# A change to a kernel

A Trainium2 kernel in raw Bass. Each change is traced through the code before it is run; then its result is given, and at the end why.

## The inputs

From the reference program:

~~~python
D_MODEL = 1024
BATCH = 1
SEQ = 512
DEPTH = 1
CHUNK = 64
EPS = 1e-6
ADA_PARTS = 6
M_HEADS = 4
M_HEAD_DIM = 256
M_WIDTH = M_HEADS * M_HEAD_DIM
CONV_WIDTH = 4
F_BIAS_LO = 3.0
F_BIAS_HI = 6.0
D_HEADS = 4
D_QK_DIM = 128
D_V_DIM = 2 * D_QK_DIM
D_QK_WIDTH = D_HEADS * 2 * D_QK_DIM
D_V_WIDTH = D_HEADS * D_V_DIM
Q_BLOCK = 128
IN_WIDTH = 2 * M_WIDTH + M_WIDTH + M_WIDTH + 2 * M_HEADS + 2 * D_QK_WIDTH + D_V_WIDTH + 2 * D_MODEL
P_HEADS = 8
N_KEYS = 128
N_EXPERTS = N_KEYS * N_KEYS
P_TOPK = 16
P_QUERY_DIM = 256
P_HALF = P_QUERY_DIM // 2
P_TOKEN_BLOCK = 128
kernel_name = "hybrid_mlstm_diffattn_peer_block"
_drawn_inputs = setup_inputs
def setup_inputs(seed: int = 0) -> dict:
    key = jax.random.key(seed)
    ks = jax.random.split(key, 26)
    f32 = jnp.float32
    def nrm(k, shape, scale):
        return jax.random.normal(k, shape, f32) * scale
    def gain(k, width):
        return 1.0 + nrm(k, (DEPTH, width), 0.05)
    f_bias = jnp.linspace(F_BIAS_LO, F_BIAS_HI, M_HEADS, dtype=f32)
    b_if = jnp.concatenate([nrm(ks[9], (DEPTH, M_HEADS), 0.1),
                            f_bias + nrm(ks[10], (DEPTH, M_HEADS), 0.1)], axis=-1)
    return {
        "x": nrm(ks[0], (BATCH, SEQ, D_MODEL), 1.0),
        "c": nrm(ks[1], (BATCH, D_MODEL), 1.0),
        "w_ada": nrm(ks[2], (DEPTH, D_MODEL, ADA_PARTS * D_MODEL), 0.5 * D_MODEL ** -0.5),
        "b_ada": nrm(ks[3], (DEPTH, ADA_PARTS * D_MODEL), 0.01),
        "g_pre_mix": gain(ks[4], D_MODEL),
        "g_post_mix": gain(ks[5], D_MODEL),
        "g_pre_ffn": gain(ks[6], D_MODEL),
        "g_post_ffn": gain(ks[7], D_MODEL),
        "w_in": nrm(ks[8], (DEPTH, D_MODEL, IN_WIDTH), D_MODEL ** -0.5),
        "b_if": b_if,
        "conv_w": nrm(ks[11], (DEPTH, CONV_WIDTH, 2 * M_WIDTH), CONV_WIDTH ** -0.5),
        "conv_b": nrm(ks[12], (DEPTH, 2 * M_WIDTH), 0.01),
        "m_head_gain": gain(ks[13], M_WIDTH),
        "lam_q1": nrm(ks[14], (DEPTH, D_QK_DIM), 0.1),
        "lam_k1": nrm(ks[15], (DEPTH, D_QK_DIM), 0.1),
        "lam_q2": nrm(ks[16], (DEPTH, D_QK_DIM), 0.1),
        "lam_k2": nrm(ks[17], (DEPTH, D_QK_DIM), 0.1),
        "d_head_gain": gain(ks[18], D_V_WIDTH),
        "w_br_m": nrm(ks[19], (DEPTH, M_WIDTH, D_MODEL), M_WIDTH ** -0.5),
        "w_br_d": nrm(ks[20], (DEPTH, D_V_WIDTH, D_MODEL), D_V_WIDTH ** -0.5),
        "w_out": nrm(ks[21], (DEPTH, D_MODEL, D_MODEL), D_MODEL ** -0.5),
        "w_query": nrm(ks[22], (DEPTH, D_MODEL, P_HEADS * P_QUERY_DIM), D_MODEL ** -0.5),
        "sub_keys": nrm(ks[23], (DEPTH, P_HEADS, 2, N_KEYS, P_HALF), P_HALF ** -0.5),
        "expert_u": nrm(ks[24], (DEPTH, N_EXPERTS, D_MODEL), D_MODEL ** -0.5),
        "expert_v": nrm(ks[25], (DEPTH, N_EXPERTS, D_MODEL), (P_HEADS * P_TOPK) ** -0.5),
    }
def setup_inputs(seed=0):
    import zlib
    import numpy as np
    out = dict(_drawn_inputs(seed))
    spreads = {}
    factors = {'g_post_ffn': 4.135, 'conv_b': 7.845}
    for name, (base, spread) in spreads.items():
        noise = np.random.default_rng([zlib.crc32(name.encode()), seed]).standard_normal(out[name].shape)
        drawn = base * np.exp(spread * noise) if base else spread * noise
        out[name] = jnp.asarray(drawn.astype(out[name].dtype))
    for name, factor in factors.items():
        out[name] = (out[name] * factor).astype(out[name].dtype)
    return out
~~~

## The kernel

This version passes the check below. Parts that the changes do not touch are left out, as marked.

~~~python
import math
from contextlib import ExitStack
import numpy as np
import concourse.bass as bass
from concourse import mybir
F32 = mybir.dt.float32
F32R = mybir.dt.float32r
U32 = mybir.dt.uint32
ALU = mybir.AluOpType
ACT = mybir.ActivationFunctionType
AX_X = mybir.AxisListType.X
P = 128
D = 1024
T = 512
KD = D // P
NT = T // P
EPS = 1e-6
HEADS = 4
DH = 256
# ... lines 20 to 22 left out
PH = 8
NK = 128
TOPK = 16
HALVES = 2
GC = 256
# ... lines 28 to 34 left out
def wait(eng, sem, value):
    if isinstance(value, int) and value <= 0:
        return
    eng.wait_ge(sem, value)
# ... lines 39 to 53 left out
class Alloc:
    sems = []
    def __init__(self, nc, tag):
        self.nc, self.tag, self.stack = nc, tag, ExitStack()
# ... lines 58 to 62 left out
    def sb(self, name, shape, dt=F32):
        return self.stack.enter_context(self.nc.sbuf_tensor(f"{self.tag}_{name}", shape, dt))
    def ps(self, name, shape, dt=F32):
        return self.stack.enter_context(self.nc.psum_tensor(f"{self.tag}_{name}", shape, dt))
    def sem(self, name):
        Alloc.sems.append(self.nc.alloc_semaphore(f"{self.tag}_{name}"))
        return Alloc.sems[-1]
    def block(self):
        return self.stack.enter_context(self.nc.Block())
def recycle_semaphores(nc, keep):
    nc.clear_and_free_semaphores([sem for sem in Alloc.sems if sem not in keep])
# ... lines 74 to 79 left out
def ada_columns(eng_sum, w_cols, silu_c, acc, step_done, count0, late=None):
    for k in range(KD):
        if late is not None and k == KD // 2:
            eng_sum.wait_ge(late, 16)
# ... lines 84 to 90 left out
def head_block(nc, con, slots, A, x_src, hi, lo):
# ... lines 92 to 94 left out
    with Alloc(nc, "head") as al:
# ... lines 96 to 101 left out
        acc = [al.sb(f"acc{i}", [P, GC]) for i in range(2)]
        row = [al.sb(f"row{i}", [1, GC]) for i in range(2)]
        x = al.sb("x", [P, NT, D])
        junk = al.sb("junk", [P, D])
# ... lines 106 to 111 left out
        rows_in, rows_b_in, consts, cols_ready, silu_ready = map(
            al.sem, ("rows_in", "rows_b_in", "consts", "cols_ready", "silu_ready"))
        a_turned, b_turned = al.sem("a_turned"), al.sem("b_turned")
        landed = [al.sem(f"landed{i}") for i in range(groups)]
        late = [al.sem(f"late{i}") for i in range(2)]
        x_in = [al.sem(f"x_in{i}") for i in range(NT)]
        acc_step, row_done, row_kept, summed_up, ada_done, scale_done, lam_in, lam_prod, lam_sum, lam_exp, lam_done = map(
            al.sem, ("acc_step", "row_done", "row_kept", "summed_up", "ada_done", "scale_done", "lam_in", "lam_prod", "lam_sum",
                     "lam_exp", "lam_done"))
        summed, meaned, powed, normed, act_normed, turned, modded, hi_done, lo_done, w_hi, w_lo = map(
            al.sem, ("summed", "meaned", "powed", "normed", "act_normed", "turned", "modded", "hi_done", "lo_done",
                     "w_hi", "w_lo"))
        block = al.block()
        def rows(eng, dst, r, src, n, sem):
            eng.dma_start(dst[r:r + n, :], src.rearrange("(r p) -> r p", p=P)).then_inc(sem, 16)
        @block.sync
        def _(sp):
# ... lines 129 to 146 left out
            for half, sems in enumerate(([landed[g] for g in PAIRS_OF[LAST]], late)):
                ks = slice(half * KD // 2, (half + 1) * KD // 2)
                for g, sem in zip(PAIRS_OF[LAST], sems):
                    sp.dma_start(raw[:, g, ks], w_ada_of(g)[:, ks]).then_inc(sem, 16)
# ... lines 151 to 169 left out
        def _(pe):
# ... lines 171 to 173 left out
            def dots(i):
# ... lines 175 to 177 left out
                for k in range(KD):
                    if g == PAIRS_OF[LAST][0] and k == KD // 2:
                        pe.wait_ge(late[0], 16)
# ... lines 181 to 240 left out
        def _(act):
            rows(act, rows_b, R_CONVW, A["conv_w"][0].rearrange("w c -> (w c)"), 64, rows_b_in)
            rows(act, rows_b, R_MGAIN, A["m_head_gain"][0], 8, rows_b_in)
            rows(act, rows_b, R_DGAIN, A["d_head_gain"][0], 8, rows_b_in)
# ... lines 245 to 257 left out
            for t in range(NT):
# ... lines 259 to 263 left out
                act.activation(junk[:], x[:, t], ACT.Square, accum_out=ss[:, t:t + 1]).then_inc(summed, 1)
# ... lines 265 to 289 left out
        def _(dve):
# ... lines 291 to 294 left out
            dve.tensor_scalar(ms[:], ss[:], 1.0 / D, EPS, ALU.mult, ALU.add).then_inc(meaned, 1)
# ... lines 296 to 306 left out
            def sums(p):
# ... lines 308 to 311 left out
                ada_columns(dve, raw[:, g], con.silu_c, acc[p % 2][:], acc_step, KD * (p - 1),
                            late[1] if p == LAST else None)
            def scales(p):
                dve.wait_ge(summed_up, p + 1)
                for at in (2 * p, KD + 2 * p):
                    dve.tensor_tensor(con.ada[:, at:at + 2], ps_ada[:, at:at + 2], con.cols_a[:, at:at + 2],
# ... lines 318 to 350 left out
class Slots:
    def __init__(self, al):
        self.whi = self.wlo = None
        self.raw = [al.sb(f"raw{i}", [P, KD, GC]) for i in range(2)]
        self.landed = [al.sem(f"landed{i}") for i in range(2)]
        self.loads = 0
    def rounded(self, al):
        self.whi, self.wlo = [[al.sb(f"{n}{i}", [P, KD, GC], F32R) for i in range(2)] for n in ("whi", "wlo")]
def project_block(nc, tag, slots, sections, make, ada=None, following=None, before=1, parts=False, begun=(), begun_k=0, closing=None,
                  between=None, third_here=False, third_next=False):
    with Alloc(nc, tag) as al:
# ... lines 362 to 366 left out
        part_hi, part_lo = al.sem("part_hi"), al.sem("part_lo")
        w_hi, w_lo, units = al.sem("w_hi"), al.sem("w_lo"), al.sem("units")
        freed = [al.sem(f"freed{i}") for i in range(4)]
        al.freed, al.banks = freed, bank
        empty_vector, empty_scalar = make(al)
        if ada:
            con, A, ada0, from_group, to_group = ada
            w_ada = A["w_ada"]
            ada_w, acc = al.sb("ada_w", [P, KD, GC]), [al.sb(f"ada_acc{i}", [P, GC]) for i in range(2)]
            ps_ada = al.ps("ps_ada", [P, 512])
            ada_in, acc_step, summed_up, ada_done = map(al.sem, ("ada_in", "acc_step", "summed_up", "ada_done"))
        plan, g0, u0 = [], 0, 0
        for kind, groups, load, operand in sections:
            per = {"T": 2, "N": 4}[kind]
            plan.append((kind, groups, load, operand, g0, u0, per))
# ... lines 382 to 430 left out
        def _(pe):
            def ada_sums(n, s):
                pe.wait_ge(acc_step, KD * (n + 1))
                for m in range(2):
                    mm = pe.matmul(ps_ada[:, bass.ds(2 * n + m, 1)],
                                   acc[s][:, m * P:(m + 1) * P], con.ones[:, 0:1], start=True, stop=True)
# ... lines 437 to 481 left out
        def view(eng):
            for sec, (kind, groups, load, operand, gb, ub, per) in enumerate(plan):
                for it in pairs(eng, groups // 2, True, sec == len(plan) - 1):
                    for s in range(2):
# ... lines 486 to 498 left out
                        if ada and from_group <= gb < to_group and eng is nc.vector:
# ... lines 500 to 502 left out
                            ada_columns(eng, ada_w, con.silu_c, acc[s][:], acc_step, KD * n)
# ... lines 504 to 544 left out
class Aside:
    GROUPS, UNITS = 4, 8
    def __init__(self, al, slots, load, hT, dst, bank):
        self.slots, self.load, self.hT, self.dst, self.bank = slots, load, hT, dst, bank
        self.base = 16 * slots.loads
        slots.loads += self.GROUPS // 2
        self.whi, self.wlo = slots.whi, slots.wlo
        self.hi_done, self.lo_done, self.unit_done, self.unit_kept = map(
            al.sem, ("aside_hi_done", "aside_lo_done", "unit_done", "unit_kept"))
# ... lines 554 to 584 left out
def mlstm_inputs_block(nc, con, slots, A, hT, qk, v, out_gate, gates, begun):
# ... lines 586 to 588 left out
    def load_gates(sp):
        sp.wait_ge(g["zeroed"], 1)
        for at, col in ROWS_OF:
            sp.dma_start(g["raw"][:, :, at:at + HEADS],
# ... lines 593 to 603 left out
    def make(al):
        acc = [al.sb(f"acc{i}", [P, T]) for i in range(2)]
        conv, silu_done = al.sem("conv"), al.sem("silu_done")
# ... lines 607 to 609 left out
        for n in ("zeroed", "landed", "cut", "done"):
            g[n] = al.sem(f"gate_{n}")
        def vector(dve, units_of, units):
# ... lines 613 to 616 left out
            for sec, it, s, c, u, bank, freed in units_of:
# ... lines 618 to 625 left out
                if sec == 0:
                    ch = 4 * it + 2 * s + c
                    wait(dve, silu_done, ch - 1)
                    dve.tensor_scalar(acc[c][:], bank[:], con.cols_b[:, bass.ds(R_CONVW + 48 + ch, 1)],
                                      con.cols_a[:, bass.ds(R_CONVB + ch, 1)], ALU.mult, ALU.add).then_inc(conv, 1)
                    for j in range(1, CONV):
                        dve.wait_ge(conv, 3 * ch + j)
                        op = dve.scalar_tensor_tensor(
                            out=acc[c][:, j:], in0=bank[:, 0:T - j],
                            scalar=con.cols_b[:, bass.ds(R_CONVW + 16 * (3 - j) + ch, 1)],
                            in1=acc[c][:, j:], op0=ALU.mult, op1=ALU.add)
# ... lines 637 to 640 left out
        def scalar(act, units_of, units):
            for sec, it, s, c, u, bank, freed in units_of:
                if sec == 0:
                    act.wait_ge(freed, it + 1)
                    act.activation(qk[:, bass.ds(4 * it + 2 * s + c, 1), :], acc[c][:].rearrange("p (a t) -> p a t", a=1),
# ... lines 646 to 656 left out
def mlstm_block(nc, con, slots, load, hT, sg, following, qk, v, out_gate, pre, y_hi, y_lo):
# ... lines 658 to 668 left out
    with Alloc(nc, "mlstm") as al:
# ... lines 670 to 677 left out
        cell, junk = al.sb("cell", [P, NT, DH]), al.sb("junk", [P, DH])
# ... lines 679 to 684 left out
        gb_kept = al.sem("gb_kept")
        ps_n = [al.ps(f"ps_n{i}", [P, T]) for i in range(NT)]
        (act_pre, dve_pre, ones_done, cols_t, col_done, floor_done, gb_done, ex_done, ee_done, mask_done, s_done,
         pt_done, pv_done, den_done, cell_done, ss_done, ms_done, pow_done, y_done, tr_done, tmp_done, hi_done,
         lo_done) = map(al.sem, (
# ... lines 690 to 697 left out
        def _(act):
# ... lines 699 to 713 left out
            for n in range(N + LATE):
# ... lines 715 to 719 left out
                for h in behind(n, 1):
                    for j in range(NT):
                        act.wait_ge(cell_done, NT * h + j + 1)
                        wait(act, ss_done, NT * h + j)
                        act.activation(junk[:], cell[:, j], ACT.Square, accum_out=ss[:, j:j + 1]).then_inc(ss_done, 1)
# ... lines 725 to 800 left out
        def _(dve):
# ... lines 802 to 833 left out
            def cells(h):
                dve.wait_ge(floor_done, 1)
                dve.wait_ge(pv_done, NT * (h + 1))
                for j in range(NT):
                    dve.tensor_tensor(pos[:, j:j + 1], ps_n[j][:, DH:DH + 1], floor[:, j, h:h + 1],
                                      ALU.max).then_inc(den_done, 1)
                dve.wait_ge(den_done, 9 * h + 4)
                for j in range(NT):
                    dve.scalar_tensor_tensor(out=den[:, j:j + 1], in0=ps_n[j][:, DH:DH + 1], scalar=-1.0,
                                             in1=pos[:, j:j + 1], op0=ALU.mult, op1=ALU.max).then_inc(den_done, 1)
                dve.wait_ge(den_done, 9 * h + 8)
                dve.reciprocal(rden[:], den[:]).then_inc(den_done, 1)
                dve.wait_ge(den_done, 9 * h + 9)
                wait(dve, y_done, NT * h)
                for j in range(NT):
                    dve.tensor_scalar(cell[:, j], ps_n[j][:, 0:DH], rden[:, j:j + 1], None,
                                      ALU.mult).then_inc(cell_done, 1)
            exponents(0)
            for n in range(N + LATE):
# ... lines 853 to 878 left out
                for h in behind(n, 0):
                    cells(h)
    return ps_s
def gated_branch_block(nc, tag, slots, load, y, sg, merged, following, begun, m_hl=None, ada=None, closing=None):
# ... lines 883 to 891 left out
    def make(al):
        prod = [al.sb(f"prod{i}", [P, T]) for i in range(2)]
        added, m_hi_done, m_lo_done, sig_done = map(al.sem, ("added", "m_hi_done", "m_lo_done", "sig_done"))
# ... lines 895 to 939 left out
def attention_block(nc, con, slots, load, hT, sg, following, qk, v, y_hi, y_lo):
# ... lines 941 to 950 left out
    with Alloc(nc, "attn") as al:
# ... lines 952 to 955 left out
        junk = al.sb("junk", [P, DH])
# ... lines 957 to 962 left out
        (s_done, masked, max_done, nb_done, p_done, rs_done, w_done, p1_done, a_done, at_done, awt_done, o_done,
         ss_done, ms_done, pow_done, y_done, tr_done, hi_done, lo_done) = map(al.sem, (
# ... lines 965 to 1021 left out
        def _(act):
            def norm(n):
# ... lines 1024 to 1032 left out
                act.activation(junk[:], ps_o[n % 2], ACT.Square, accum_out=ss[n % 2][:]).then_inc(ss_done, 1)
# ... lines 1034 to 1112 left out
def finish_block(nc, con, slots, A, m_hl, y, x, late_w, x_src, x1, kept_rows, hi, lo, begun):
# ... lines 1114 to 1117 left out
    w_hi_of, w_lo_of = [[own[0], own[1], late[0], late[1]] for own, late in zip((slots.whi, slots.wlo), late_w)]
    cols = lambda g: slice(g * GC, (g + 1) * GC)
    tokens = lambda t: slice(t * P, (t + 1) * P)
    with Alloc(nc, "fin") as al:
# ... lines 1122 to 1124 left out
        row_a, row_b = al.sb("row_a", [P, D]), al.sb("row_b", [P, D])
        h1 = al.sb("h1", [P, D])
# ... lines 1127 to 1130 left out
        h = [con.late[:, :, i * P:(i + 1) * P] for i in range(2)]
# ... lines 1132 to 1135 left out
        freed, x_in = [al.sem(f"freed{i}") for i in range(4)], [al.sem(f"x_in{i}") for i in range(NT)]
        (w_hi, w_lo, units, sq_done, diag_done, spread, row_done, sum_done, ms_done, pow_done, x1_done, ss2_done,
         turner_done, turned, modded, high_done, low_done, back, h0_kept, stored) = map(al.sem, (
# ... lines 1139 to 1141 left out
        cut_hi, cut_lo = al.sem("cut_hi"), al.sem("cut_lo")
        PIECES = [slice(k, k + 2) for k in range(0, KD, 2)]
# ... lines 1144 to 1146 left out
        def _(sp):
# ... lines 1148 to 1158 left out
            sp.dma_start(kept_rows[0], row_b[:]).then_inc(stored, 16)
            sp.wait_ge(h0_kept, 4)
            sp.dma_start(kept_rows[1], h1[:]).then_inc(stored, 16)
# ... lines 1162 to 1235 left out
        def _(act):
# ... lines 1237 to 1242 left out
            def keep_row(n):
                act.wait_ge(spread, n + 1)
                row = row_a if n < 2 else row_b
# ... lines 1246 to 1251 left out
            def square_tile(t):
                act.wait_ge(x1_done, t + 1)
                wait(act, ss2_done, t)
                junk = h1 if t < NT - 1 else row_a
                act.activation(junk[:], x[:, t], ACT.Square, accum_out=ss2[:, t:t + 1]).then_inc(ss2_done, 1)
# ... lines 1257 to 1268 left out
            for n, ks in enumerate(PIECES):
                act.activation(w_hi_of[1][:, ks], raw[1][:, ks],
                               ACT.Copy).then_inc(cut_hi if n < len(PIECES) - 1 else w_hi, 1)
# ... lines 1272 to 1293 left out
            for half in range(2):
                keep_h(h1, 1, half)
# ... lines 1296 to 1298 left out
        def _(dve):
# ... lines 1300 to 1315 left out
            def mean(kind, t):
# ... lines 1317 to 1323 left out
                dve.tensor_scalar(ms[kind][:, t:t + 1], src[:, t:t + 1], 1.0 / D, EPS, ALU.mult,
# ... lines 1325 to 1346 left out
            for n, ks in enumerate(PIECES):
                dve.wait_ge(*((cut_hi, n + 1) if n < len(PIECES) - 1 else (w_hi, 1)))
                dve.tensor_tensor(w_lo_of[1][:, ks], raw[1][:, ks], as_f32(w_hi_of[1][:, ks]),
                                  ALU.subtract).then_inc(cut_lo if n < len(PIECES) - 1 else w_lo, 1)
# ... lines 1351 to 1378 left out
class Consts:
    def __init__(self, al):
        self.ident, self.ones = al.sb("ident", [P, P]), al.sb("ones", [P, P])
        self.iota, self.pow_half = al.sb("iota", [P, P]), al.sb("pow_half", [P, 8])
        self.cols_a, self.cols_b = al.sb("cols_a", [P, NROWS_A]), al.sb("cols_b", [P, NROWS_B])
        self.silu_c, self.ada = al.sb("silu_c", [P, KD]), al.sb("ada", [P, 48])
        self.lam_cols, self.lam = al.sb("lam_cols", [P, 4]), al.sb("lam", [P, 1])
        self.gate_bias = al.sb("gate_bias", [HEADS, 2])
        self.scale_a, self.scale_b = al.sb("scale_a", [P, KD]), al.sb("scale_b", [P, KD])
        self.h0 = al.sb("h0", [P, D])
        self.sel = self.h0[0:HEADS, 0:HEADS * P].rearrange("q (h c) -> q h c", h=HEADS)
        self.late = al.sb("late", [P, KD, TD])
        self.gate_a, self.gate_b = al.sb("gate_a", [P, KD]), al.sb("gate_b", [P, KD])
def mixer(nc, con, slots, A, hT, x1, kept_rows, begun):
# ... lines 1393 to 1422 left out
    with Alloc(nc, "fin_y") as af:
        y, x_rows = af.sb("y", [P, NT, D]), af.sb("x", [P, NT, D])
        late_w = [[af.sb(f"late_{n}{i}", [P, KD, GC], F32R) for i in range(2)] for n in ("whi", "wlo")]
        af.sb("m", [P, 2 * KD, T])
        return finish_block(nc, con, slots, A, m_hl, y, x_rows, late_w, x, x1, kept_rows, *hT, begun_out)
U_RING, G_TOK = 4, 4
NG = 2
# ... lines 1430 to 1437 stand in the diff
        self.flat, self.taken = flat, 0
    def part(self, a, b, dt=F32):
        ap = self.flat[:, self.taken:self.taken + a * b]
        self.taken += a * b
        if dt != F32:
            ap = ap.bitcast(dt)
# ... lines 1444 to 1449 stand in the diff
        self.lists = [lists[:, 2 * t * HC * TOPK:2 * (t + 1) * HC * TOPK] for t in range(NT)]
        self.sc = [al.sb(f"sc{i}", [P, NT * HALVES, NK]) for i in range(2)]
        self.struck = al.sb("struck", [P, NT * HALVES, NK])
        self.kept, self.found, self.searched = map(al.sem, ("kept", "found", "searched"))
        self.top, self.ix = zip(*[self.views(x) for x in self.lists])
    @staticmethod
# ... lines 1456 to 1487 stand in the diff
def query_block(nc, con, slots, ring, A, hT, begun):
    with Alloc(nc, "query") as al:
        raw, landed, base = slots.raw, slots.landed, 16 * slots.loads
        slots.loads += PH // 2
        whi, wlo = slots.whi, slots.wlo
        keys_t, qry = al.sb("keys_t", [P, HC, NK]), al.sb("qry", [P, HC, T])
        keys = [al.sb(f"keys{i}", [P, HC // 2, NK]) for i in range(2)]
        rt = Routing(al)
        begun_home = [al.ps(f"begun{i}", [P, T]) for i in range(2)]
        bank = begun + [al.ps(f"bank{i}", [P, T]) for i in range(2)]
        ps = [al.ps(f"ps{i}", [P, 4, NK]) for i in range(4)]
        freed = [al.sem(f"freed{i}") for i in range(4)]
        keys_in, w_hi, w_lo, units, turned, keys_kept, scored = map(al.sem, (
            "keys_in", "w_hi", "w_lo", "units", "turned", "keys_kept", "scored"))
# ... lines 1502 to 1504 left out
        def _(sp):
            for i in range(2):
                half = A["sub_keys"][0][i * PH // 2:(i + 1) * PH // 2]
                sp.dma_start(keys[i][:], half.rearrange("h c n d -> n (h c) d")).then_inc(keys_in, 16)
            for g in range(2, PH):
                wait(sp, w_lo, g - 2)
                sp.dma_start(raw[g % 2][:], load(sp, g // 2, g % 2)).then_inc(landed[g % 2], 16)
            for m in range(U_RING):
                sp.wait_ge(w_lo, PH - 2 + m // 2)
                ring.load_u(sp, A, m)
        @block.gpsimd
        def _(pool):
            for g in range(1, PH):
# ... lines 1518 to 1520 left out
        def _(pe):
# ... lines 1522 to 1536 left out
            def scores(h):
                for c in range(HALVES):
                    pe.wait_ge(freed[(2 * h + c) % 4], h // 2 + 1)
                for q in range(2):
                    wait(pe, rt.kept, 2 * (h - 2) + q + 1)
# ... lines 1542 to 1548 left out
            for q in range(4):
                for m in range(4):
                    mm = pe.transpose(ps[q][:, m, :], keys[q // 2][:, 4 * (q % 2) + m, :], con.ident[:])
                mm.then_inc(turned, 1)
            for g in range(1, PH):
# ... lines 1554 to 1557 left out
            scores(PH - 1)
        @block.scalar
        def _(act):
            def keep_scores(h):
                for q in range(2):
                    act.wait_ge(scored, 2 * h + q + 1)
                    wait(act, rt.searched, h - 1)
                    act.activation(rt.sc[h % 2][:, 4 * q:4 * q + 4, :], ps[2 * (h % 2) + q][:],
                                   ACT.Copy).then_inc(rt.kept, 1)
            for g in range(PH):
                if g + 1 < PH:
# ... lines 1569 to 1577 left out
            keep_scores(PH - 1)
        @block.vector
        def _(dve):
# ... lines 1581 to 1583 left out
            for h in range(PH - LATE_HEADS):
                for piece in range(PIECES):
                    rt.search(dve, h, piece)
    return rt
class Ring:
    def __init__(self, al, slots):
        self.tile = [slots.raw[i // 2][:, (i % 2) * KD // 2:(i % 2 + 1) * KD // 2, :].rearrange("p k n -> p (k n)")
                     for i in range(U_RING)]
        self.u_in, self.v_in = [[al.sem(f"{n}{i}") for i in range(U_RING)] for n in ("u_in", "v_in")]
    def load_u(self, sp, A, n):
        s = n % U_RING
        sp.dma_start(self.tile[s], A["expert_u"][n * P:(n + 1) * P, :]).then_inc(self.u_in[s], 16)
    def load_v(self, sp, A, n):
# ... lines 1597 to 1609 stand in the diff
        g, c = r // SLOTS, r % SLOTS
# ... lines 1611 to 1622 stand in the diff
        g, c, k = r // SLOTS, r % SLOTS, r % KEPT
        act.wait_ge(self.dot_done, r + 1)
        act.activation(self.raw[:, k:k + 1], self.dots[:, k:k + 1], ACT.Gelu).then_inc(self.raw_done, 1)
        act.wait_ge(self.raw_done, r + 1)
        act.activation(self.coef[:, k:k + 1], self.raw[:, k:k + 1], ACT.Copy,
# ... lines 1628 to 1634 stand in the diff
        else:
            dve.wait_ge(self.acc_done, r)
            dve.scalar_tensor_tensor(out=acc, in0=v, scalar=self.coef[:, k:k + 1], in1=acc,
                                     op0=ALU.mult, op1=ALU.add).then_inc(self.acc_done, 1)
PAIR_BLOCKS = (0, 0, 1, 16), (16, 1, 4, 8), (40, 4, 8, 4), (56, 8, 16, 1)
# ... lines 1640 to 1647 stand in the diff
    at = [[] for n in range(NEXP)]
    for s in range(R_STEPS):
        at[FIRST_ROUTE + s * 2 // 3].append((0, s))
    for j in range(2 * R_STEPS):
        at[FIRST_SLOT - 1 + j * 3 // 2].append((1 + j // R_STEPS, j % R_STEPS))
    return at
def slots_of_steps():
    at, r = [[] for n in range(NEXP)], 0
    for n in range(FIRST_SLOT, NEXP):
        if n >= S0 or (n - FIRST_SLOT) % 3 != 2:
            at[n].append(r)
            r += 1
    return at
ROUTE_AT, IN_AT = route_steps(), slots_of_steps()
AFTER = IN_AT[-1][-1] + 1
class RouteSpace:
    def __init__(self, wide, main, rest):
        self.pick = wide.part(SLOTS, TOPK)
        self.cand, self.cand2 = main.part(PH, PAIRS), main.part(PH, PAIRS)
        self.ixf = main.part(HC, TOPK)
        self.best, self.bpos = main.part(PH, TOPK), main.part(PH, TOPK, U32)
        self.eg, self.ge = main.part(PH, TOPK), main.part(PH, TOPK)
        self.rank = [main.part(PH, TOPK) for c in range(HALVES)]
        self.shifted = [rest.part(PH, TOPK, U32) for i in range(3)]
        self.gsum, self.ginv = rest.part(1, PH)[:, 0, :], rest.part(1, PH)[:, 0, :]
def experts(nc, con, ring, rt, A, x1, kept_rows, lists1, dst):
    with Alloc(nc, "xp") as al:
        big = al.sb("w", [P, NK * TD])
        w = big[:].rearrange("p (n t) -> p n t", t=TD)
        cells = lambda a, b: big[:, a * TD:b * TD]
# ... lines 1678 to 1687 stand in the diff
        slot = [slot_all[:, i * TD:(i + 1) * TD] for i in range(3)]
        early = Pieces(cells(80, 112))
        spaces = [RouteSpace(early, early, early)] * 3
        rest = Pieces(slot_all[:])
        spaces.append(RouteSpace(Pieces(con.late[:].rearrange("p k t -> p (k t)")), Pieces(hot_all[:]), rest))
        key = [[(rest if o == 3 else early).part(PH, TOPK) for c in range(HALVES)] for o in range(NT)]
        chunk = lambda ap: ap.rearrange("p (h k) -> p h k", h=PH)
        gate = [chunk(got.gate[0]), early.part(PH, TOPK), early.part(PH, TOPK), chunk(got.gate[1])]
        top, ix = [[views[t] for t in (0, 2, 3)] for views in (rt.top, rt.ix)]
        top.append(again_top)
        ix.append(again_ix)
# ... lines 1699 to 1702 left out
        ps_g = [b[:].rearrange("p (k n) -> p k n", n=NK) for b in bank[4:6]]
        distance, ps_s = [b[:].rearrange("p (k n) -> p k n", n=NK) for b in bank[6:8]]
        out = [[bank[4 + 2 * t + h] for h in range(2)] for t in range(ND)]
        (u_done, gelu_done, chosen, exp_done, sub_done, keys_done, ranked, is_rank, picked, sum_inv, slots_t, slots_done,
         away, measured, hot_j_done, hot_i_done, g_done, g_kept, g_in_place, w_in_place) = map(al.sem, (
# ... lines 1708 to 1710 left out
        (v_used, closed, again_in, h1_in, row_b_in, x_in, ss_done, summed, chain_done, pow_done, yg_done, dve_sum, stored,
         ss0_done, ms0_done, pow0_done, y0_done, sum0_done) = map(al.sem, (
             "v_used", "closed", "again_in", "h1_in", "row_b_in", "x_in", "ss_done", "summed", "chain_done", "pow_done",
             "yg_done", "dve_sum", "stored", "ss0_done", "ms0_done", "pow0_done", "y0_done", "sum0_done"))
        STAGES, RANKS = 10, 9
        group_of = lambda n: n - S0 if S0 <= n < S0 + N_HOT else None
# ... lines 1717 to 1727 stand in the diff
                ring.load_u(sp, A, n)
            for n in range(NEXP):
                if n < U_RING:
                    sp.wait_ge(u_done, NEXP - 3 + n)
                else:
                    sp.wait_ge(v_used, n - 3)
# ... lines 1734 to 1745 stand in the diff
                    rows, half = slice((NG + t) * P, (NG + t + 1) * P), slice(h * 512, (h + 1) * 512)
                    sp.wait_ge(dve_sum, 2 * t + h + 1)
                    sp.dma_start(dst[rows, half], x[:, NG + t, half]).then_inc(stored, 16)
# ... lines 1749 to 1752 left out
        def _(pe):
            def products(n):
# ... lines 1755 to 1757 left out
                for k in range(KD):
                    mm = pe.matmul(ps_u[n % 4][:, 0:TD], u_of[n % U_RING][:, k, :], con.late[:, k, :], start=(k == 0),
# ... lines 1760 to 1784 left out
            for n in range(NEXP):
# ... lines 1786 to 1793 left out
                if n < NEXP - 1:
                    mm.then_inc(v_used, 1)
        @block.scalar
        def _(act):
# ... lines 1798 to 1816 left out
            def keep_gates(q, n):
# ... lines 1818 to 1820 left out
                act.activation(w[:, n:NK, G_TOK * q:G_TOK * (q + 1)], ps_g[q % 2].rearrange("p k n -> p n k")[:, n:NK, :],
                               ACT.Copy).then_inc(g_kept, 1)
            def exponents(o):
                act.wait_ge(sub_done, o + 1)
# ... lines 1825 to 1831 stand in the diff
                q = group_of(n + 1)
                if q is not None:
                    distances(q)
                for r in IN_AT[n - 1] if n else []:
                    got.weigh(act, r)
# ... lines 1837 to 1844 left out
            for r in range(AFTER - 1, 2 * SLOTS):
                got.weigh(act, r)
                if r == AFTER + 3:
# ... lines 1848 to 1854 stand in the diff
                    for m in range(2 * ND):
                        act.wait_ge(closed, m + 1)
                        act.wait_ge(ss0_done, 1)
                        wait(act, ss_done, m)
                        act.activation(junk[:, 0:512], out[m // 2][m % 2][:], ACT.Square,
# ... lines 1860 to 1862 left out
        @block.gpsimd
        def _(pool):
            def power0(g):
# ... lines 1866 to 1873 stand in the diff
                pool.tensor_tensor(rstd[:, t:t + 1], ms[:, t:t + 1], con.pow_half[:, 0:1], ALU.pow).then_inc(pow_done, 1)
            power0(1)
        @block.vector
        def _(dve):
            def at(o, k):
                dve.wait_ge(chosen, STAGES * o + k)
            def top8(out8, src, o, k):
                for h in range(PH):
                    op = dve.max(out=out8(h), in_=src(h))
                op.then_inc(chosen, 1)
                at(o, k)
            def where(out8, vals, src, o, k):
                for h in range(PH):
                    op = dve.max_index(out=out8(h), in_max=vals(h), in_values=src(h))
                op.then_inc(chosen, 1)
                at(o, k)
            def strike(out64, vals, src, o, k):
                for h in range(PH):
                    op = dve.match_replace(out=out64(h), in_to_replace=vals(h), in_values=src(h), imm_value=NEG)
                op.then_inc(chosen, 1)
                at(o, k)
            def route(o, s):
                at8 = lambda ap, half: lambda h: ap[:, h, 8 * half:8 * half + 8]
                e = spaces[o]
# ... lines 1898 to 1905 stand in the diff
                        dve.wait_ge(g_done, N_HOT)
                        dve.wait_ge(measured, N_HOT)
                    dve.tensor_copy(e.ixf, ix[o]).then_inc(chosen, 1)
                    t4 = top[o].rearrange("p (h c) k -> p h c k", c=2)
                    for at0, a0, a1, b1 in PAIR_BLOCKS:
                        shape = [P, PH, a1 - a0, b1]
# ... lines 1912 to 1916 left out
                    at(o, 2)
# ... lines 1918 to 1922 left out
                elif s == 3:
                    top8(at8(e.best, 1), c2_of, o, 6)
                    wait(dve, exp_done, o)
                    dve.tensor_tensor(e.eg, e.best, e.best[:, :, 0:1].to_broadcast([P, PH, TOPK]),
# ... lines 1927 to 1929 left out
                elif s == 5:
# ... lines 1931 to 1935 left out
                    if o == 3:
                        dve.wait_ge(v_used, 3)
                    dve.tensor_tensor(gate[o], e.ge, e.ginv.unsqueeze(2).to_broadcast([P, PH, TOPK]),
                                      ALU.mult).then_inc(chosen, 1)
                else:
                    c, s = (s - 6) // 3, (s - 6) % 3
                    p4 = e.pick.rearrange("p (h k) a -> p h k a", h=PH)
                    if s == 0:
                        at(o, 10)
                        wait(dve, keys_done, 2 * o + c)
                        opts = con.iota[:, 0:TOPK].unsqueeze(1).to_broadcast([P, SLOTS, TOPK])
                        mine = e.rank[c].rearrange("p h k -> p (h k)").unsqueeze(2).to_broadcast([P, SLOTS, TOPK])
                        dve.tensor_tensor(e.pick, mine, opts, ALU.is_equal).then_inc(is_rank, 1)
                    elif s == 1:
                        dve.wait_ge(is_rank, HALVES * o + c + 1)
                        nums = e.ixf.rearrange("p (h c) k -> p h c k", c=2)[:, :, c, :].unsqueeze(2).to_broadcast(
                            [P, PH, TOPK, TOPK])
                        dve.tensor_tensor(p4, p4, nums, ALU.mult).then_inc(picked, 1)
                    else:
                        dve.wait_ge(picked, HALVES * o + c + 1)
                        dve.tensor_reduce(key[o][c].rearrange("p h k -> p (h k)"), e.pick, AX_X, ALU.add).then_inc(keys_done, 1)
                        if c == 1 and o in (0, 3):
                            dve.wait_ge(keys_done, 2 * o + 2)
                            dve.scalar_tensor_tensor(out=chunk(got.idx[o // 3]), in0=key[o][0], scalar=float(NK),
                                                     in1=key[o][1], op0=ALU.mult, op1=ALU.add).then_inc(got.idx_done, 1)
            def pair_ranks(o, before):
# ... lines 1962 to 1989 left out
                at(o, before)
# ... lines 1991 to 2015 left out
            rows_of = lambda r: con.h0[:] if r < SLOTS else h1
            def slot_work(r):
                if r == SLOTS:
# ... lines 2019 to 2025 stand in the diff
                dve.wait_ge(ss0_done, g + 1)
                dve.tensor_scalar(ms0[:, g:g + 1], ss0[:, g:g + 1], 1.0 / D, EPS, ALU.mult, ALU.add).then_inc(ms0_done, 1)
            def scale0(g):
                dve.wait_ge(pow0_done, g + 1)
                dve.wait_ge(row_b_in, 16)
                dve.wait_ge(got.acc_done, SLOTS * (g + 1))
                dve.scalar_tensor_tensor(out=got.acc[g], in0=got.acc[g], scalar=rstd0[:, g:g + 1], in1=row_b,
                                         op0=ALU.mult, op1=ALU.mult).then_inc(y0_done, 1)
            def sum0(g):
                dve.wait_ge(x_in, 16 * NT)
                dve.wait_ge(y0_done, g + 1)
                dve.tensor_tensor(x[:, g], x[:, g], got.acc[g], ALU.add).then_inc(sum0_done, 1)
            def mean(t):
# ... lines 2039 to 2042 left out
                dve.tensor_scalar(ms[:, t:t + 1], ssum[:, t:t + 1], 1.0 / D, EPS, ALU.mult, ALU.add).then_inc(chain_done, 1)
            def with_gain(m):
                t, h = m // 2, m % 2
                dve.wait_ge(ss_done, m + 1)
                dve.tensor_tensor(yg[:, m, :], out[t][h][:], row_b[:, h * 512:(h + 1) * 512],
                                  ALU.mult).then_inc(yg_done, 1)
            def add_half(m):
                t, half = m // 2, slice(m % 2 * 512, (m % 2 + 1) * 512)
                dve.wait_ge(pow_done, t + 1)
                dve.wait_ge(yg_done, m + 1)
# ... lines 2053 to 2060 stand in the diff
                    copy_slots(1)
                    copy_slots(2)
                if group_of(n + 1) is not None:
                    weighted_rows(group_of(n + 1))
# ... lines 2065 to 2071 left out
            for r in range(AFTER, 2 * SLOTS):
                slot_work(r)
                if r - AFTER < R_STEPS:
# ... lines 2075 to 2083 stand in the diff
                        with_gain(2 * t)
                        mean(t)
                        with_gain(2 * t + 1)
            got.add(dve, 2 * SLOTS - 1)
# ... lines 2088 to 2092 left out
def build_program(nc, A, out):
    Alloc.sems = []
    x1 = nc.dram_tensor("x1_scratch", (T, D), F32, kind="Internal").ap()
    kept_rows = nc.dram_tensor("rows_scratch", (2, P, D), F32, kind="Internal").ap()
    lists1 = nc.dram_tensor("lists_scratch", (P, 2 * HC * TOPK), F32, kind="Internal").ap()
    with Alloc(nc, "con") as al:
        con, slots = Consts(al), Slots(al)
        with Alloc(nc, "weights") as aw:
# ... lines 2101 to 2105 left out
            rt = query_block(nc, con, slots, ring, A, hT, begun)
        experts(nc, con, ring, rt, A, x1, kept_rows, lists1, out.rearrange("b s d -> (b s) d"))
# ... lines 2108 to 2110 left out
def kernel(**inputs):
# ... lines 2112 to 2115 left out
    for name in NAMES:
        a = np.asarray(inputs[name])
        if name == "expert_u":
            a = a.reshape(NK, NK, KD, P).transpose(0, 3, 2, 1).reshape(NK * P, KD * NK)
# ... lines 2120 to 2124 left out
    rows = np.concatenate([np.asarray(inputs[name])[0] for name in ("expert_u", "expert_v")], axis=1)
    arrays["in_expert_rows"] = rows
    views["expert_rows"] = nc.dram_tensor("in_expert_rows", rows.shape, mybir.dt.from_np(rows.dtype),
# ... lines 2128 to 2132 left out
~~~

## The check

Each version is built for the chip and then run in the instruction-level simulator with its race detector on. The run must end, and the outputs must be finite and agree with the reference within bounds. A version can fail by a data race, a semaphore race, a deadlock, NaN or inf, wrong values, a read of memory that it has not written, or a refusal by the build. The simulator fills memory that was never written with NaN and refuses most reads of bytes that still belong to an earlier tile.

## Change 1, to the kernel above

~~~diff
--- before.py
+++ after.py
@@ -1430,8 +1430,12 @@
 ND = NT - NG
 T0, TD = NG * P, ND * P
 SLOTS = PH * TOPK
-ROWS = 4
+ROWS, MORE, EXTRA = 4, 124, 2
 KEPT = 8
+def buffer_of(r):
+    return r % ROWS if r < MORE else (r - MORE + ROWS) % (ROWS + EXTRA)
+def lands_as(r):
+    return 16 * len([q for q in range(r + 1) if buffer_of(q) == buffer_of(r)])
 NEXP = NK
 class Pieces:
     def __init__(self, flat):
@@ -1444,6 +1448,9 @@
         return ap.rearrange("p (a b) -> p a b", b=b)
 HC = PH * HALVES
 PIECES, LATE_HEADS = 4, 2
+ALL, FIRST, OTHERS = range(NT * HALVES), range(HALVES), range(HALVES, NT * HALVES)
+SEARCHES = ([(h, ALL) for h in range(PH - LATE_HEADS)] + [(h, FIRST) for h in range(PH - LATE_HEADS, PH)] +
+            [(h, OTHERS) for h in range(PH - LATE_HEADS, PH)])
 class Routing:
     def __init__(self, al):
         lists = al.sb("lists", [P, 2 * NT * HC * TOPK])
@@ -1456,32 +1463,33 @@
     def views(flat):
         both = Pieces(flat)
         return both.part(HC, TOPK), both.part(HC, TOPK, U32)
-    def search(self, dve, h, piece):
+    def search(self, dve, n, piece):
+        h, xs = SEARCHES[n]
         sc, struck, lo8, hi8 = self.sc[h % 2], self.struck, slice(0, 8), slice(8, 16)
         each = [(x, self.top[x // HALVES][:, HALVES * h + x % HALVES, :], self.ix[x // HALVES][:, HALVES * h + x % HALVES, :])
-                for x in range(NT * HALVES)]
+                for x in xs]
         if piece == 0:
             dve.wait_ge(self.kept, 2 * h + 2)
             for x, top, ix in each:
                 op = dve.max(out=top[:, lo8], in_=sc[:, x, :])
             op.then_inc(self.found, 1)
         elif piece == 1:
-            dve.wait_ge(self.found, 4 * h + 1)
+            dve.wait_ge(self.found, 4 * n + 1)
             for x, top, ix in each:
                 op = dve.max_index(out=ix[:, lo8], in_max=top[:, lo8], in_values=sc[:, x, :])
             op.then_inc(self.found, 1)
         elif piece == 2:
-            dve.wait_ge(self.found, 4 * h + 2)
+            dve.wait_ge(self.found, 4 * n + 2)
             for x, top, ix in each:
                 op = dve.match_replace(out=struck[:, x, :], in_to_replace=top[:, lo8], in_values=sc[:, x, :],
                                        imm_value=NEG)
             op.then_inc(self.found, 1)
         else:
-            dve.wait_ge(self.found, 4 * h + 3)
+            dve.wait_ge(self.found, 4 * n + 3)
             for x, top, ix in each:
                 op = dve.max(out=top[:, hi8], in_=struck[:, x, :])
             op.then_inc(self.found, 1)
-            dve.wait_ge(self.found, 4 * h + 4)
+            dve.wait_ge(self.found, 4 * n + 4)
             for x, top, ix in each:
                 op = dve.max_index(out=ix[:, hi8], in_max=top[:, hi8], in_values=struck[:, x, :])
             op.then_inc(self.searched, 1)
@@ -1597,13 +1605,14 @@
         s = n % U_RING
         sp.dma_start(self.tile[s], A["expert_v"][0][n * P:(n + 1) * P, :]).then_inc(self.v_in[s], 16)
 class Gathered:
-    def __init__(self, al, late):
-        self.rows = al.sb("rows", [P, ROWS, 2 * D])
+    def __init__(self, al, late, more):
+        rows = al.sb("rows", [P, ROWS, 2 * D])
+        self.rows = [rows[:, i, :] for i in range(ROWS)] + more
         acc, idx, gate = al.sb("acc", [P, D]), al.sb("idx", [P, SLOTS], U32), al.sb("gate", [P, SLOTS])
         late_acc, late_idx, late_gate = late
         self.acc, self.idx, self.gate = [acc[:], late_acc], [idx[:], late_idx], [gate[:], late_gate]
         self.dots, self.raw, self.coef = [al.sb(n, [P, KEPT]) for n in ("dots", "raw", "coef")]
-        self.row_in = [al.sem(f"row_in{i}") for i in range(ROWS)]
+        self.row_in = [al.sem(f"row_in{i}") for i in range(ROWS + EXTRA)]
         self.idx_done, self.dot_done, self.raw_done, self.coef_done, self.acc_done = map(
             al.sem, ("idx_done", "dot_done", "raw_done", "coef_done", "acc_done"))
     def fetch(self, pool, r, table):
@@ -1611,12 +1620,12 @@
         if c == 0:
             pool.wait_ge(self.idx_done, g + 1)
         at = bass.IndirectOffsetOnAxis(ap=self.idx[g][:, c:c + 1], axis=0)
-        wait(pool, self.acc_done, r - ROWS + 1)
-        pool.indirect_dma_start(out=self.rows[:, r % ROWS, :], out_offset=None, in_=table,
-                                in_offset=at).then_inc(self.row_in[r % ROWS], 16)
+        wait(pool, self.acc_done, r - (ROWS if r < MORE else ROWS + EXTRA) + 1)
+        pool.indirect_dma_start(out=self.rows[buffer_of(r)], out_offset=None, in_=table,
+                                in_offset=at).then_inc(self.row_in[buffer_of(r)], 16)
     def dot(self, dve, r, h_rows):
-        u, k = self.rows[:, r % ROWS, 0:D], r % KEPT
-        dve.wait_ge(self.row_in[r % ROWS], 16 * (r // ROWS + 1))
+        u, k = self.rows[buffer_of(r)][:, 0:D], r % KEPT
+        dve.wait_ge(self.row_in[buffer_of(r)], lands_as(r))
         dve.scalar_tensor_tensor(out=u, in0=u, scalar=1.0, in1=h_rows, op0=ALU.mult, op1=ALU.mult,
                                  accum_out=self.dots[:, k:k + 1]).then_inc(self.dot_done, 1)
     def weigh(self, act, r):
@@ -1628,7 +1637,7 @@
                        scale=self.gate[g][:, c:c + 1]).then_inc(self.coef_done, 1)
     def add(self, dve, r):
         g, c, k = r // SLOTS, r % SLOTS, r % KEPT
-        acc, v = self.acc[g], self.rows[:, r % ROWS, D:2 * D]
+        acc, v = self.acc[g], self.rows[buffer_of(r)][:, D:2 * D]
         dve.wait_ge(self.coef_done, r + 1)
         if c == 0:
             dve.tensor_scalar(acc, v, self.coef[:, k:k + 1], None, ALU.mult).then_inc(self.acc_done, 1)
@@ -1640,8 +1649,9 @@
 PAIRS = 64
 ROUTED = 0, 2, 3, 1
 R_STEPS = 12
-FIRST_ROUTE = LATE_HEADS * PIECES
-FIRST_SLOT = FIRST_ROUTE + R_STEPS * 2 // 3 + 2
+FIRST_ROUTE = LATE_HEADS
+REST = FIRST_ROUTE + R_STEPS * 2 // 3
+FIRST_SLOT = REST + 2
 S0 = FIRST_SLOT + 2 * R_STEPS * 3 // 2
 N_HOT = TD // G_TOK
 def route_steps():
@@ -1678,10 +1688,11 @@
         again = cells(0, 2)
         again_top, again_ix = Routing.views(again)
         late_idx, late_gate = cells(2, 3)[:, 0:SLOTS].bitcast(U32), cells(2, 3)[:, SLOTS:2 * SLOTS]
-        h1, acc1, row_b, junk = cells(4, 8), cells(8, 12), cells(12, 16), cells(16, 20)
-        x = cells(20, 36).rearrange("p (t d) -> p t d", d=D)
-        yg = cells(36, 44).rearrange("p (m d) -> p m d", d=512)
-        got = Gathered(al, (acc1, late_idx, late_gate))
+        more = [cells(4, 12), cells(12, 20)]
+        h1, acc1, row_b, junk = cells(20, 24), cells(24, 28), cells(28, 32), cells(32, 36)
+        x = cells(36, 52).rearrange("p (t d) -> p t d", d=D)
+        yg = cells(52, 60).rearrange("p (m d) -> p m d", d=512)
+        got = Gathered(al, (acc1, late_idx, late_gate), more)
         hot_all, slot_all = al.sb("hot", [P, 4 * G_TOK * NK]), al.sb("slot", [P, 3 * TD])
         hot = [hot_all[:, i * G_TOK * NK:(i + 1) * G_TOK * NK].rearrange("p (k n) -> p k n", n=NK) for i in range(4)]
         hot_j, hot_i = hot[0:2], hot[2:4]
@@ -1717,11 +1728,11 @@
         gated = lambda n: G_TOK * min(max(n + 1 - S0, 0), N_HOT)
         placed = lambda n: max(n + 1 - S0, 0)
         u_of = [tile.rearrange("p (k n) -> p k n", k=KD) for tile in ring.tile]
-        FIRST_END, DENSE_END = SLOTS + 2, 2 * SLOTS - 12
+        FIRST_END, DENSE_END = SLOTS + 44, 2 * SLOTS - 8
         block = al.block()
         @block.sync
         def _(sp):
-            sp.wait_ge(rt.searched, PH)
+            sp.wait_ge(rt.searched, len(SEARCHES))
             sp.dma_start(lists1, rt.lists[1]).then_inc(away, 16)
             for n in range(U_RING, NEXP):
                 sp.wait_ge(u_done, n - 3)
@@ -1734,12 +1745,12 @@
                 ring.load_v(sp, A, n)
                 if n == 5:
                     sp.dma_start(again, lists1).then_inc(again_in, 16)
-                if n == 11:
+                if n == 27:
                     sp.dma_start(h1, kept_rows[1]).then_inc(h1_in, 16)
-                if n == 19:
+                if n == 35:
                     sp.dma_start(row_b, kept_rows[0]).then_inc(row_b_in, 16)
-                if n >= 27 and n % 4 == 3 and n < 27 + 4 * NT:
-                    t = (n - 27) // 4
+                if n >= 43 and n % 4 == 3 and n < 43 + 4 * NT:
+                    t = (n - 43) // 4
                     sp.dma_start(x[:, t], x1[t * P:(t + 1) * P, :]).then_inc(x_in, 16)
             for t in range(ND):
                 for h in range(2):
@@ -1825,7 +1836,7 @@
                 act.activation(spaces[o].ge, spaces[o].eg, ACT.Exp).then_inc(exp_done, 1)
             def square(g):
                 act.wait_ge(got.acc_done, SLOTS * (g + 1))
-                act.wait_ge(v_used, 20)
+                act.wait_ge(v_used, 36)
                 wait(act, ss0_done, g)
                 act.activation(junk, got.acc[g], ACT.Square, accum_out=ss0[:, g:g + 1]).then_inc(ss0_done, 1)
             for n in range(NEXP):
@@ -1848,7 +1859,7 @@
                     exponents(3)
                 if r == FIRST_END:
                     square(0)
-                if r == FIRST_END + 8:
+                if r == FIRST_END + 11:
                     act.wait_ge(sum0_done, 1)
                     act.dma_start(dst[0:P, :], x[:, 0]).then_inc(stored, 16)
                 if r == DENSE_END:
@@ -1866,8 +1877,10 @@
                 pool.wait_ge(ms0_done, g + 1)
                 pool.tensor_tensor(rstd0[:, g:g + 1], ms0[:, g:g + 1], con.pow_half[:, 0:1], ALU.pow).then_inc(pow0_done, 1)
             for r in range(2 * SLOTS):
+                if r == MORE:
+                    pool.wait_ge(v_used, 20)
                 got.fetch(pool, r, A["expert_rows"])
-                if r == FIRST_END + ROWS:
+                if r == FIRST_END + 8:
                     power0(0)
             for t in range(ND):
                 pool.wait_ge(chain_done, t + 1)
@@ -1898,8 +1911,8 @@
                 c_of, c2_of = (lambda h: e.cand[:, h, :]), (lambda h: e.cand2[:, h, :])
                 if s == 0:
                     wait(dve, keys_done, 2 * o)
-                    if o == 0:
-                        dve.wait_ge(rt.searched, PH)
+                    if o < 3:
+                        dve.wait_ge(rt.searched, PH if o == 0 else len(SEARCHES))
                     if o == 3:
                         dve.wait_ge(again_in, 16)
                         dve.wait_ge(u_done, NEXP)
@@ -2019,7 +2032,7 @@
                     dve.wait_ge(h1_in, 16)
                 got.dot(dve, r, rows_of(r))
                 if r == SLOTS + 1:
-                    dve.wait_ge(v_used, 12)
+                    dve.wait_ge(v_used, 28)
                 if r > 0:
                     got.add(dve, r - 1)
             def mean0(g):
@@ -2053,8 +2066,9 @@
                 dve.scalar_tensor_tensor(out=x[:, NG + t, half], in0=yg[:, m, :], scalar=rstd[:, t:t + 1],
                                          in1=x[:, NG + t, half], op0=ALU.mult, op1=ALU.add).then_inc(dve_sum, 1)
             for n in range(NEXP):
-                if n < FIRST_ROUTE:
-                    rt.search(dve, PH - LATE_HEADS + n // PIECES, n % PIECES)
+                if n < FIRST_ROUTE or REST <= n < REST + LATE_HEADS:
+                    for piece in range(PIECES):
+                        rt.search(dve, PH - LATE_HEADS + (n if n < FIRST_ROUTE else n - REST + LATE_HEADS), piece)
                 for o, s in ROUTE_AT[n]:
                     route(o, s)
                 if n == S0 - 1:
@@ -2075,9 +2089,9 @@
                     route(3, r - AFTER)
                 if r == FIRST_END + 2:
                     mean0(0)
-                if r == FIRST_END + 5:
+                if r == FIRST_END + 8:
                     scale0(0)
-                if r == FIRST_END + 6:
+                if r == FIRST_END + 9:
                     sum0(0)
                 if r == DENSE_END + 2:
                     for t in range(ND):
~~~

### Trace

1. Diff, in order.
 - Constants: `MORE = 124`, `EXTRA = 2`, `buffer_of`, `lands_as`: row buffers 0..5.
 - `SEARCHES`: ten searches replace eight; `search` indexes by n over `xs`; `found` counts 4n+k.
 - `Gathered`: `rows` becomes a list of four buffers plus `more`; six `row_in` semaphores; `fetch`, `dot` and `add` follow.
 - Schedule: `FIRST_ROUTE = 2`, `REST = 10`, `FIRST_SLOT = 12`.
 - Cells of `big`: `more` at 4..20, `h1` 20, `acc1` 24, `row_b` 28, `junk` 32, `x` 36..52, `yg` 52..60.
 - `FIRST_END = 172`, `DENSE_END = 248`; sp waits for `searched` 10; loads move to n = 27, 35, 43 and on; `v_used` waits become 36, 28, 20; dst, power0, scale0 and sum0 offsets move.
 - DVE loop: searches at n = 0, 1, 10, 11; `route` waits on `searched` for o < 3.

2. Ring of rows. r = 120..123 use buffers 0..3; r = 124, 125 use 4, 5; r = 126..129 use 0..3; r = 130 uses 4. Does the freeing wait name the previous user? For r = 126 the wait is `acc_done` 121, which is add(120), the last user of buffer 0. For r = 130 it is 125, add(124). For r = 255 it is 250, add(249), with the same buffer (135 % 6 = 129 % 6). `lands_as(126)` is 16·32 = 512: 31 uses of buffer 0 through r = 120, plus this one. At most one DMA per semaphore is in flight, because the previous one was consumed. Closed by `wait(pool, self.acc_done, ...)`.

3. Cells reused during the v phase. A cell is 256 floats, 1 KiB, one row of `w`. `more` ends at cell 20; pool waits for `v_used` 20 at r = 124. `h1` at n = 27 has `v_used` 24, its end. `row_b` at n = 35 has 32. `x` at n = 43, 47, 51, 55 has 40, 44, 48, 52, each equal to its quarter's end. `junk` waits for 36. `acc1` ends at 28; add(128) runs in slot_work(129) after `v_used` 28. `yg` is written after `ss_done`, which follows `closed`. All sizes match: `cells(4, 12)` holds 2048 floats, that is 2·D.

4. Can pool's wait at r = 124 hang the v phase? `slots_of_steps` gives 24 slots for n = 12..47 and 80 for n = 48..127, so AFTER = 104. The u phase needs fetches up to 103 only. route(3) runs at r = 104..115 and sets the second index before r = 128. No printed v-phase wait depends on r ≥ 124.

5. Tail order. square(0) follows weigh(172); mean0 follows slot_work(174); pool's power0 follows fetch(180), which needs `acc_done` 175, met in slot_work(175). scale0 at 180 gets `pow0_done` after that fetch. sum0 comes at 181, and Act waits for it at 183 after dot(183). At 248 Act waits on `closed`; DVE at 250 waits on `ss_done`; fetch(255) needs add(249), done in slot_work(250). No cycle.

6. Search counters. Each search adds 4 to `found` and 1 to `searched`. In the query block n = 0..5 is the head. Later indexes are 6, 7 at n = 0, 1 and 8, 9 at n = 10, 11. Route 0 waits for `searched` 8 and reads list 0, filled by FIRST (x = 0, 1). Route 1 starts at n = 11, after search 9 in that iteration, with `searched` 10. The counts hold.

7. Do the memories of the late searches still exist at n = 10 and 11? `Routing` allocates `lists`, `sc0`, `sc1` and `struck` from the `query` Alloc, which closes when `query_block` returns. `experts` then allocates over those bytes. In KiB from the base of `query`: keys_t 8, qry 32, keys 8, so lists 48..56, sc 56..64, struck 64..68. The base of `query` lies above the weights Alloc, while `w` starts where weights started. The weights hold whi and wlo, 4·8 = 32 KiB. The allocation of hT is on left-out lines; hi and lo for 8·512 floats are 16 KiB each, which would put `query` 64 KiB above `w`.

8. Check of that offset against printed use. With 64, lists lie in cells 112..120, sc in 120..128, and struck at 128..132. `early = Pieces(cells(80, 112))` ends exactly where lists begin; it covers only dead qry and keys. With weights alone (32), lists would sit at 80..88 under `early`, whose `pick` is written by route 0 before routes 1 and 2 read their lists, and the passing version could not work. So the offset is at least 64, and struck begins at or beyond the end of `w` (128 KiB). An offset of 96 or more would be needed to leave `rows`, and nothing printed supplies that.

9. What lies at 128? After `w` the next `sb` is `rows = al.sb("rows", [P, ROWS, 2 * D])`, 32 KiB at 128..160. Buffer 0 is 128..136, so `struck` lies inside row buffer 0. Route step 11 of o = 0 is at n = 2 + 11·2//3 = 9 and increments `idx_done`. Pool passes `wait_ge(self.idx_done, 1)`; for r = 0 the `acc_done` wait is for −3 and is skipped; the indirect DMA writes buffer 0. At n = 10 and 11 DVE runs `match_replace(out=struck[:, x, :] ...)` for x = 2..7, then `max` and `max_index` on struck. Those wait on `found` only. Nothing orders them with the fetch.

10. Was this ordered before? Formerly all searches ran at n < 8, ahead of route 0 on DVE, and its first step waited for `searched` 8, so struck was dead before `idx_done`. The change moves two searches behind `idx_done` and adds no wait. Issue order on DVE does not hold back a DMA issued by pool. dot(0) waits for the landing, but it first runs at n = 12.

11. A second suspicion: sp now waits for `searched` 10 before loading u tile 4, and that count comes at n = 11. DVE needs `exp_done` of route 0 at n = 4 or 5 (step 3 is at n = 4). If Act places exponents(0) behind the Gelu of product 4, that is a cycle: Gelu 4, tile 4, `searched` 10, `exp_done`. If it comes ahead of that Gelu, tiles 0..3 suffice. The order inside Act's loop is on left-out lines, so this is unresolved.

12. Weighing. The row ring, cell moves and tail close. The printed lines lead to an unordered overlap: pool's fetch of r = 0 into row buffer 0 against DVE's late searches in `struck`. It rests on the layout inferred in step 8, which the printed `early` range supports. The possible cycle of step 11 would come first if the hidden order is unfavourable. The forecast is a data race in SBUF around n = 10.

Verdict before the run: it fails with a data race (chance of passing: 12 in 100).

### Result

The version read memory that it had not written, or went out of bounds.

~~~text
RuntimeError: Attempt to read data for sbuf tensor query_struck (id: 147) accessed memory that's potentially conflicting with
  - xp_rows (line 64, 
~~~

## Trying a fix

Steps 9 and 10 found this: `query_struck` (id 147) is the late searches' `struck`, `xp_rows` the ring whose buffer 0 `fetch(0)` fills; the message is cut after "line 64,". Pool must wait for `searched` 10 before its first fetch, covering every row buffer.

~~~diff
--- before.py
+++ after.py
@@ -1877,4 +1877,5 @@
                 pool.wait_ge(ms0_done, g + 1)
                 pool.tensor_tensor(rstd0[:, g:g + 1], ms0[:, g:g + 1], con.pow_half[:, 0:1], ALU.pow).then_inc(pow0_done, 1)
+            pool.wait_ge(rt.searched, len(SEARCHES))
             for r in range(2 * SLOTS):
                 if r == MORE:
~~~

Search 9 is the last use of `struck`, and its increment makes `searched` 10, so no fetch can then write under a late search. DVE reaches that increment at n = 11 and first needs a row at n = 12, so no cycle follows from the printed lines. The error implies that route 0 had finished, which makes the cycle of step 11 unlikely. A later fault in the moved cells or the tail could still have been hidden. Chance of passing: 84 in 100.

The patched version passed the check.

The pass confirms the missing order and shows that `pool.wait_ge(rt.searched, len(SEARCHES))` closes no cycle; on a chip the patched version was not run. It cures the fault and keeps the change. It gives up the overlap of fetches 0 to 3 with the searches at n = 10 and 11. By the layout inferred in step 8 `struck` meets buffer 0 only, but pool issues its fetches in order, so a wait before fetch 0 holds back the others too. "First needs a row at n = 12" and the forecast's cycle argument also lean on left-out lines.

## Why change 1 failed

The rule, as the message and the patched run bear it out, is one of ownership: the simulator refuses most reads of a closed block's tensor while a later block's tensor holds the bytes read, taken by a write. Before the change the same bytes overlapped, but every search ran ahead of route 0 on DVE, hence before `idx_done` could release a row write.

A chip would likely be harmed (not run): the DMA can overwrite scores between `match_replace` and `max`, or `match_replace` can spoil row 0's expert_u half. The Trainium skill, in "Trainium Architecture — The Big Picture", calls unsynchronised concurrent access to the same memory a real hazard.

The trace in hindsight. Steps 7 to 10 reached the cause, with the right tensors, bytes and order. Step 12 went wrong: "The forecast is a data race in SBUF". It took the missing order as the first report and did not test the stated check that "refuses most reads of bytes that still belong to an earlier tile". Once the fetch has written `rows`, a read of `struck`, such as the one in `op = dve.max(out=top[:, hi8], in_=struck[:, x, :])`, can break ownership, so that refusal should have been weighed beside the race. The printed part of the message does not name the instruction that read.

Step 11 left a possible cycle open, between `sp.wait_ge(rt.searched, len(SEARCHES))` and `exp_done`. The patched version keeps those lines and ends, so that cycle does not exist there. The recounted ring values, cell ranges and `AFTER` = 104 hold.

To carry over. When uses of a closed block's tensor are moved behind the signal that releases a later block's write, add up which of the new tensors lie over its bytes. If the write's target overlaps them, the write must be ordered after the last use. Without that order the report may be a refused read and not a race.
